# A change to a kernel

A Trainium2 kernel in raw Bass. Each change is traced through the code before it is run; then its result is given, and at the end why.

## The inputs

From the reference program:

~~~python
D_MODEL = 1024
BATCH = 1
SEQ = 256
DEPTH = 2
N_EVEN = (DEPTH + 1) // 2
N_ODD = DEPTH // 2
D_PLE = 256
D_FF = 2816
EPS = 1e-6
N_NORMS = 5
NEG_BIG = -1e30
F_MIN = 1e-6
LB_MAX = 0.999
A_HEADS = 8
A_HEAD_DIM = 64
A_WIDTH = A_HEADS * A_HEAD_DIM
A_CHUNK = 128
B_HEADS = 4
B_KEY_DIM = 128
B_VAL_DIM = 128
B_KW = B_HEADS * B_KEY_DIM
B_VW = B_HEADS * B_VAL_DIM
B_CHUNK = 64
EVEN_IN = 2 * A_WIDTH + 2 * B_KW + 2 * B_VW
EVEN_OUT = A_WIDTH + B_VW
C_HEADS = 8
C_NOPE = 128
C_ROPE = 64
C_V = 128
C_QK = C_NOPE + C_ROPE
Q_LORA = 384
KV_LORA = 256
ODD_IN = Q_LORA + KV_LORA + C_ROPE
ATTN_BLOCK = 128
ROPE_THETA = 10000.0
ATTN_SCALE = C_QK ** -0.5
DEPTH_2 = 1
ATTN_HEADS = 6
ATTN_HEAD_DIM = 64
ATTN_WIDTH = ATTN_HEADS * ATTN_HEAD_DIM
MOBA_BLOCK = 256
MOBA_TOPK = 3
MOBA_QUERY_CHUNK = 64
SSD_HEADS = 6
SSD_HEAD_DIM = 64
SSD_WIDTH = SSD_HEADS * SSD_HEAD_DIM
SSD_GROUPS = 2
SSD_STATE = 128
SSD_CONV = 4
SSD_CHUNK = 128
XBC_WIDTH = SSD_WIDTH + 2 * SSD_GROUPS * SSD_STATE
def setup_inputs(seed=0):
    out = dict(first_inputs(seed))
    for name, value in second_inputs(seed + 1).items():
        if name != "x":
            out[name + "_2"] = value
    return out
def setup_inputs(seed=0):
    import zlib
    import numpy as np
    out = dict(_drawn_inputs(seed))
    spreads = {}
    factors = {'gmlp_v_norm': 8.0,
     'gmlp_b_s': 8.0,
     'hgrn_out_norm': 8.0,
     'mla_q_a_norm': 8.0,
     'mla_kv_a_norm': 8.0,
     'mla_q_norm': 8.0,
     'mla_k_norm': 8.0,
     'conv_b_2': 7.12,
     'd_skip_2': 23.657,
     'ssd_norm_2': 15.111,
     'norm_ffn_2': 2.918,
     'norm_mix_2': 3.086,
     'dt_bias_2': 2.812,
     'a_log_2': 3.428,
     'pool_scale_2': 8.0}
    for name, (base, spread) in spreads.items():
        noise = np.random.default_rng([zlib.crc32(name.encode()), seed]).standard_normal(out[name].shape)
        drawn = base * np.exp(spread * noise) if base else spread * noise
        out[name] = __import__('jax').numpy.asarray(drawn.astype(out[name].dtype))
    for name, factor in factors.items():
        out[name] = (out[name] * factor).astype(out[name].dtype)
    return out
~~~

## The kernel

This version passes the check below. Parts that the changes do not touch are left out, as marked.

~~~python
import math
from contextlib import ExitStack
import concourse.bass as bass
from concourse import mybir
class Steps:
    def __init__(self, sem, names, calls=1):
        self.sem, self.names, self.calls, self.said = sem, names, calls, 0
    def after(self, name, call=0):
        return call * len(self.names) + self.names.index(name) + 1
    def done(self, instruction, name, call=0):
        self.said += 1
        assert self.said == self.after(name, call), (name, self.names[(self.said - 1) % len(self.names)])
        instruction.then_inc(self.sem, 1)
def build_block(nc, io, out):
    f32, f32r, i32 = mybir.dt.float32, mybir.dt.float32r, mybir.dt.int32
    ALU, ACT, AX = mybir.AluOpType, mybir.ActivationFunctionType, mybir.AxisListType
    P = 128
    T, D = io["x"].shape[1:]
    TT = T // P
    KT = D // P
    FF = io["ffn_w_gate"].shape[3]
    HC = 256
    NCH = FF // HC
    EPS = 1e-6
    assert T == 256 and D == 1024 and FF % HC == 0
    SLOT = 2048
    RING = 3
    FFN_SLOTS = 3 * NCH
    PLAN = ["ffn", "even", "ffn", "ple", "ffn", "mla", "ffn", "ple", "hybrid", "ffn"]
    SLOTS_OF = {"ffn": FFN_SLOTS, "even": 16, "ple": 5, "mla": 13, "hybrid": 16}
    base, total = [], 0
# ... lines 32 to 35 left out
    features_base, banks_so_far, calls_so_far = [], 0, 0
# ... lines 37 to 48 left out
    with ExitStack() as stack:
        def sb(name, shape, dt=f32):
            return stack.enter_context(nc.sbuf_tensor(name, shape, dt))
        def sem(name):
            return stack.enter_context(nc.semaphore(name))
        raw = sb("raw", [P, RING, SLOT])
        wh = sb("wh", [P, RING, SLOT], f32r)
        wl = sb("wl", [P, RING, SLOT], f32r)
        x = sb("x_rows", [P, TT, D])
        xn = sb("xn", [P, TT, D])
        hth = sb("hth", [P, KT, T], f32r)
        htl = sb("htl", [P, KT, T], f32r)
# ... lines 61 to 65 left out
        ident = sb("ident", [P, P])
# ... lines 67 to 72 left out
        mean_sq = sb("mean_sq", [P, TT])
        rstd = sb("rstd", [P, TT])
        minus_half = sb("minus_half", [P, 16])
# ... lines 76 to 86 left out
        pos_i = sb("pos_i", [P, TT], i32)
        lb = sb("lb", [P, 3, 4])
        arena = sb("arena", [P, 20552])
        ps = stack.enter_context(nc.psum_tensor("ps", [P, 8, 512], f32))
# ... lines 91 to 96 stand in the diff
        x_loaded = sem("x_loaded")
        params_loaded = sem("params_loaded")
        rows_loaded = sem("rows_loaded")
        ident_ready = sem("ident_ready")
# ... lines 101 to 107 left out
        rstd_ready = sem("rstd_ready")
        rows_ready = sem("rows_ready")
# ... lines 110 to 118 left out
        stored = sem("stored")
# ... lines 120 to 128 left out
        act_link, dve_link, pool_link = Chain(act_chain), Chain(dve_chain), Chain(pool_chain)
        def load_slot(sp, n, pieces):
            if n >= RING:
                sp.wait_ge(split_ready, n - RING + 1)
            assert len(pieces) == 2
            for dst, src in pieces:
                sp.dma_start(dst, src).then_inc(raw_loaded[n % RING], 16)
        def raw_view(n, k, w):
            return raw[:, n % RING, 0:k * w].rearrange("p (k n) -> p k n", k=k)
        width = [SLOT] * total
        for s, name in enumerate(PLAN):
            if name == "mla":
                width[base[s] + 2] = 8 * 192
                for j in (3, 6, 7, 8):
                    width[base[s] + j] = 3 * 384
            if name == "hybrid":
# ... lines 145 to 157 stand in the diff
              .then_inc(split_ready, 1)
        class Ahead:
            def __init__(self, split):
                self.split, self.n = split, 0
            def through(self, eng, n):
                while self.n <= min(n, total - 1):
                    self.split(eng, self.n)
                    self.n += 1
            def before(self, eng, n):
                self.through(eng, n + RING - 1)
        act_ahead, dve_ahead = Ahead(split_high), Ahead(split_low)
        def take_slot(pe, n):
            pe.wait_ge(split_ready, n + 1)
        def product(o, xh, xl, a, b, first, last):
            nc.tensor.matmul(o, xh, b, start=first, stop=False)
            nc.tensor.matmul(o, xh, a, start=False, stop=False)
            return nc.tensor.matmul(o, xl, a, start=False, stop=last)
        def by_rows(outs, k, n, kk, w, first, last, off=0, cols_n=None):
            c = cols_n or w
            a, b = wh[:, n % RING, kk * w + off:kk * w + off + c], wl[:, n % RING, kk * w + off:kk * w + off + c]
            for tt in range(TT):
                m = product(outs[tt], hth[:, k, tt * P:(tt + 1) * P], htl[:, k, tt * P:(tt + 1) * P], a, b, first, last)
            return m
        def by_columns(o, k, n, kk, w, off, first, last):
            c = kk * w + off
            a, b = wh[:, n % RING, c:c + P], wl[:, n % RING, c:c + P]
            nc.tensor.matmul(o, b, hth[:, k, :], start=first, stop=False)
            nc.tensor.matmul(o, a, hth[:, k, :], start=False, stop=False)
            return nc.tensor.matmul(o, a, htl[:, k, :], start=False, stop=last)
        def project_out(pe, s, c, n, by_halves=True, rest=None, order=(0, 1, 2, 3)):
            for j in range(4):
                take_slot(pe, n + j)
                turned_by(pe, s, c, j + 1)
                pieces = [(kk, half, tt) for kk in range(2) for half in range(2) for tt in range(TT)]
                if j == 3:
                    pieces.sort(key=lambda v: v[1] if by_halves else v[2])
                for i, (kk, half, tt) in enumerate(pieces):
                    k, at = 2 * order[j] + kk, kk * D + half * 512
                    m = product(bank(4 + 2 * tt + half), hth[:, k, tt * P:(tt + 1) * P], htl[:, k, tt * P:(tt + 1) * P],
                                wh[:, (n + j) % RING, at:at + 512], wl[:, (n + j) % RING, at:at + 512], j + kk == 0, j + kk == 4)
# ... lines 198 to 201 left out
                m.then_inc(weights_used, 1)
        def load_square(sp, n, w, order=(0, 1, 2, 3)):
# ... lines 204 to 212 left out
        def rows_product(pe, n, outs, first_of=None, halfway=None):
            for half in range(2):
# ... lines 215 to 219 left out
                m.then_inc(weights_used, 1)
                if half == 0 and halfway is not None:
                    halfway()
        def columns_product(pe, n, outs, w, first_of=None):
            for half in range(2):
                take_slot(pe, n + half)
                for kk in range(4):
                    if first_of is not None and kk % 2 == 0:
                        turned_by(pe, first_of, 0, 2 * half + kk // 2 + 1)
                    for j, o in enumerate(outs):
                        m = by_columns(o, 4 * half + kk, n + half, kk, w, j * P, half + kk == 0, half + kk == 4)
                m.then_inc(weights_used, 1)
        def turn_bank(b, n_k, src, to):
            for k in range(2 * b, min(2 * b + 2, n_k)):
                for tt in range(TT):
                    at = (k % 2) * T + tt * P
                    m = nc.tensor.transpose(ps[:, to, at:at + P], src[:, tt, k * P:(k + 1) * P], ident[:, :])
            m.then_inc(turned, 1)
        def turn_x(pe, s, b, to):
# ... lines 239 to 242 left out
            turn_bank(b, KT, x, to)
        def turn_act(act, s, c, n_k, gain=None, banks=(0, 1, 2, 3), dst=None, part=None, order=(0, 1, 2, 3)):
            dst = hth if dst is None else dst
            for i in range(*(part or (0, (n_k + 1) // 2))):
                b = order[i]
                act.wait_ge(turned, bank_base[s][c] + i + 1)
                for k in range(2 * b, min(2 * b + 2, n_k)):
                    o = (k % 2) * T
                    g = 1.0 if gain is None else cols[:, gain + k:gain + k + 1]
                    m = nc.scalar.activation(dst[:, k, :], ps[:, banks[b], o:o + T], ACT.Copy, scale=g)
                m.then_inc(cols_high, 1)
        def turn_dve(dve, s, c, n_k, gain=None, banks=(0, 1, 2, 3), dst=None, dst_h=None, part=None, order=(0, 1, 2, 3)):
            dst = htl if dst is None else dst
            dst_h = hth if dst_h is None else dst_h
            for i in range(*(part or (0, (n_k + 1) // 2))):
                b = order[i]
                dve.wait_ge(cols_high, bank_base[s][c] + i + 1)
                for k in range(2 * b, min(2 * b + 2, n_k)):
                    o = (k % 2) * T
                    g = 1.0 if gain is None else cols[:, gain + k:gain + k + 1]
                    m = nc.vector.scalar_tensor_tensor(out=dst[:, k, :], in0=ps[:, banks[b], o:o + T], scalar=g,
                                                       in1=dst_h[:, k, :].bitcast(f32), op0=ALU.mult, op1=ALU.subtract)
                m.then_inc(cols_low, 1)
# ... lines 266 to 272 stand in the diff
            if s == 0:
                act.wait_ge(x_loaded, 16 * TT)
            else:
                act.wait_ge(x_ready, 4 * s)
            for tt in range(TT):
                nc.scalar.activation(xn[:, tt, :], x[:, tt, :], ACT.Square, scale=1 / math.sqrt(D),
                                     accum_out=mean_sq[:, tt:tt + 1]).then_inc(sq_ready, 1)
        def norm_pool(pool, s):
            for tt in range(TT):
                pool.wait_ge(sq_ready, TT * s + tt + 1)
                pool_link(pool, nc.gpsimd.tensor_scalar(mean_sq[:, tt:tt + 1], mean_sq[:, tt:tt + 1], EPS, None, ALU.add))
# ... lines 284 to 292 stand in the diff
            rms(dve, s)
            for tt in range(TT):
                m = nc.vector.tensor_scalar(r_diag[:, tt, :], ident[:, :], rstd[:, tt:tt + 1], None, ALU.mult)
            m.then_inc(r_steps, 1)
# ... lines 297 to 305 left out
        def add_result(dve, s, scale):
            dve_ahead.before(dve, base[s] + SLOTS_OF[PLAN[s]] - 1)
            for half in range(2):
                if half == 0:
                    dve.wait_ge(half_ready, len([p for p in PLAN[:s] if p != "ple"]) + 1)
                else:
                    dve.wait_ge(weights_used, base[s] + SLOTS_OF[PLAN[s]])
                for tt in range(TT):
                    a = x[:, tt, half * 512:(half + 1) * 512]
                    nc.vector.scalar_tensor_tensor(out=a, in0=bank(4 + 2 * tt + half), scalar=scale, in1=a,
                                                   op0=ALU.mult, op1=ALU.add).then_inc(x_ready, 1)
        def ffn_load(sp, n, w_gate, w_up, w_down):
# ... lines 318 to 320 left out
            def gate_up(slot, half, c0):
                v = raw_view(slot, 4, 2 * HC)
                return [(v[:, :, 0:HC], g[:, 4 * half:4 * half + 4, bass.ds(c0, HC)]),
                        (v[:, :, HC:2 * HC], u[:, 4 * half:4 * half + 4, bass.ds(c0, HC)])]
            def down(slot, k0):
# ... lines 326 to 332 stand in the diff
                    pieces = gate_up(n + 2 + j, j, i * HC + HC) if j < 2 else down(n + 4, i * 2)
                    for dst, src in pieces:
                        sp.dma_start(dst, src).then_inc(raw_loaded[(n + 2 + j) % RING], 16)
            load_slot(sp, n + FFN_SLOTS - 1, down(n + FFN_SLOTS - 1, 2 * (NCH - 1)))
        def ffn_pe(pe, n, s, f):
            def gate_up(place, k, b=0):
                m = by_rows([bank(b), bank(b + 1)], k, place, k % 4, 2 * HC, k == 0, k == KT - 1)
                if k % 4 == 3:
                    m.then_inc(weights_used, 1)
            def down(place, first, last, halfway=None):
# ... lines 343 to 355 stand in the diff
                m.then_inc(weights_used, 1)
            def turn_product(b=2):
                for kk in range(2):
                    for tt in range(TT):
                        at = kk * T + tt * P
                        m = nc.tensor.transpose(ps[:, b, at:at + P], prod[:, tt, kk * P:(kk + 1) * P], ident[:, :])
                m.then_inc(prod_turned, 1)
            def chunk(c, first):
                for half in range(2):
                    pe.wait_ge(split_ready, c * 3 + (n + half))
                    for kk in range(4):
                        gate_up(n + 2 + half, 4 * half + kk)
                pe.wait_ge(prod_low, c + f * NCH)
                pe.wait_ge(split_ready, c * 3 + (n + 2))
                down(n + 4, first, False)
                pe.wait_ge(prod_ready, c + (f * NCH + 1))
                turn_product()
            turn_x(pe, s, 0, FFN_BANKS[0])
            turn_x(pe, s, 1, FFN_BANKS[1])
# ... lines 375 to 385 stand in the diff
                    turn_x(pe, s, 2, FFN_BANKS[2])
                    turn_x(pe, s, 3, FFN_BANKS[3])
            for half in range(2):
                take_slot(pe, n + 2 + half)
                for kk in range(4):
                    gate_up(n + 2 + half, 4 * half + kk, 2)
# ... lines 392 to 395 left out
            take_slot(pe, n + 4)
# ... lines 397 to 408 left out
            for half in range(2):
                take_slot(pe, n + 3 * c - 1 + half)
                for kk in range(4):
                    gate_up(n + 3 * c - 1 + half, 4 * half + kk)
            pe.wait_ge(prod_low, c + f * NCH)
            take_slot(pe, n + 3 * c + 1)
            down(n + 3 * c + 1, False, False, turn_last)
            pe.wait_ge(prod_low, (f + 1) * NCH)
            take_slot(pe, n + FFN_SLOTS - 1)
            down(n + FFN_SLOTS - 1, False, True)
        def ffn_act(act, n, s, f):
            def silu(used, b=0):
                act.wait_ge(weights_used, used)
                for tt in range(TT):
                    nc.scalar.activation(silu_g[:, tt, :], ps[:, b + tt, 0:HC], ACT.Silu, scale=rstd[:, tt:tt + 1]).then_inc(silu_ready, 1)
# ... lines 424 to 427 left out
            def split(c, j):
                r = (n + j) % RING
                act.wait_ge(raw_loaded[r], c * 32 + 32 * ((n + j) // RING + 1))
                act.wait_ge(weights_used, c * 3 + (n + j - RING + 1))
                nc.scalar.activation(wh[:, r, :], raw[:, r, :], ACT.Copy).then_inc(high_ready, 1)
# ... lines 433 to 455 left out
            if s + 1 in ple_of:
                turn_act(act, s + 1, 0, 2, dst=p_high, banks=(3,))
            act_ahead.before(act, n + FFN_SLOTS - 1)
        def ffn_dve(dve, n, s, f):
            def multiply(c, b=0):
                for tt in range(TT):
                    dve.wait_ge(silu_ready, c * TT + (f * NCH * TT + tt + 1))
                    m = nc.vector.scalar_tensor_tensor(out=prod[:, tt, :], in0=ps[:, b + tt, HC:2 * HC], scalar=rstd[:, tt:tt + 1],
                                                       in1=silu_g[:, tt, :], op0=ALU.mult, op1=ALU.mult)
                m.then_inc(prod_ready, 1)
            def low(c, b=2, to=prod_l, high=prod_h):
                dve.wait_ge(prod_high, c + (f * NCH + 1))
                nc.vector.tensor_tensor(to[:, :, :], bank(b).rearrange("p (k t) -> p k t", k=2),
                                        high[:, :, :].bitcast(f32), ALU.subtract).then_inc(prod_low, 1)
            def split(c, j):
                r = (n + j) % RING
                dve.wait_ge(high_ready, c * 3 + (n + j + 1))
                nc.vector.tensor_tensor(wl[:, r, :], raw[:, r, :], wh[:, r, :].bitcast(f32), ALU.subtract)\
                  .then_inc(split_ready, 1)
# ... lines 475 to 489 left out
            dve_ahead.n += 3 * (NCH - 3)
            dve_ahead.through(dve, n + FFN_SLOTS - 1)
            multiply(NCH - 1)
            dve_ahead.through(dve, n + FFN_SLOTS)
# ... lines 494 to 504 stand in the diff
        p_loaded = sem("p_loaded")
        tile_ready = sem("tile_ready")
        p_rows = arena[:, 0:TT * HC].rearrange("p (t n) -> p t n", t=TT)
        ple_sq = arena[:, 1024:1024 + TT * D].rearrange("p (t n) -> p t n", t=TT)
        gained = arena[:, 5120:5120 + TT * D].rearrange("p (t n) -> p t n", t=TT)
        ple_ms = arena[:, 4096:4096 + TT]
        ple_rs = arena[:, 4100:4100 + TT]
        gain_row = arena[:, 8192:8192 + D]
        ples = {s: PLAN[:s].count("ple") for s in range(len(PLAN))}
        ple_of = {s: ples[s] for s in range(len(PLAN)) if PLAN[s] == "ple"}
        def ple_fetch(act, l):
            act.dma_start(gain_row[:, :], io["norm_gains"][l, 4:5, :].partition_broadcast(P)).then_inc(gain_loaded, 16)
            act.dma_start(p_rows, io["p"][l, 0].rearrange("(t p) n -> p t n", p=P)).then_inc(p_loaded, 16)
        def ple_load(sp, s, l):
            n = base[s]
            v = io["ple_w_proj"][l].rearrange("(k p) n -> p k n", p=P)
            load_slot(sp, n, [(raw_view(n, 2, D)[:, j:j + 1, :], v[:, j:j + 1, :]) for j in range(2)])
            load_square(sp, n + 1, io["ple_w_gate"][l])
        PLE_BANKS = (4, 6, 5, 7)
        def ple_pe(pe, s, l):
            n = base[s]
# ... lines 526 to 528 left out
            take_slot(pe, n)
            for tt in range(TT):
                for kk in range(2):
                    for half in range(2):
                        c = kk * D + half * 512
                        m = product(bank(2 * tt + half), p_high[:, kk, tt * P:(tt + 1) * P], p_low[:, kk, tt * P:(tt + 1) * P],
                                    wh[:, n % RING, c:c + 512], wl[:, n % RING, c:c + 512], kk == 0, kk == 1)
# ... lines 536 to 538 left out
            m.then_inc(weights_used, 1)
            turned_by(pe, s, 1, 4)
            project_out(pe, s, 1, n + 1, by_halves=False)
        def ple_act(act, s, l):
            n = base[s]
# ... lines 544 to 548 left out
            for tt in range(TT):
                if tt == 0:
                    act.wait_ge(tile_ready, l + 1)
                else:
                    act.wait_ge(weights_used, n + 5)
                ple_gate.done(nc.scalar.activation(xn[:, tt, :], ps[:, 4 + 2 * tt:6 + 2 * tt, :], ACT.Sigmoid,
                                                   scale=rstd[:, tt:tt + 1]), f"sigmoid{tt}", l)
            for tt in range(TT):
                act.wait_ge(ple_vector.sem, ple_vector.after(f"product{tt}", l))
                ple_gate.done(nc.scalar.activation(ple_sq[:, tt, :], xn[:, tt, :], ACT.Square, scale=1 / math.sqrt(D),
                                                   accum_out=ple_ms[:, tt:tt + 1]), f"squares{tt}", l)
# ... lines 560 to 566 left out
        def ple_dve(dve, s, l):
# ... lines 568 to 571 left out
            for tt in range(TT):
# ... lines 573 to 576 left out
                nc.vector.tensor_tensor(gained[:, tt, :], xn[:, tt, :], gain_row[:, :], ALU.mult).then_inc(dve_chain, 1)
                dve_link.n += 1
            for tt in range(TT):
                dve.wait_ge(ple_rstd.sem, ple_rstd.after(f"rstd{tt}", l))
# ... lines 581 to 595 left out
        def scaled_rows(dst, b, func, w=512):
# ... lines 597 to 636 left out
        EV_PE = Steps(sem("even_pe"), ["w_turned", "scores0", "scores1", "keys_turned", "scores2", "scores3", "deltas", "mixed", "o"])
        EV_ACT = Steps(sem("even_act"), ["sigmoid", "log", "exp_km", "exp_mid", "exp_b", "exp_ke", "exp_gap", "exp_last", "v", "w_cols",
                                         "av", "u", "keys", "g", "o_copied", "o_squared"])
        EV_DVE = Steps(sem("even_dve"), ["f", "floor", "cum", "diff_mid", "diff_end", "diff_gap", "diff_last", "queries", "keys0",
                                         "decayed", "v_squares", "keys1", "v_normed", "gate", "states", "masked", "o_squares"])
        EV_POOL = Steps(sem("even_pool"), ["reset", "w_masked", "kd_zeros", "zeros", "v_rstd", "o_rstd"])
# ... lines 643 to 653 left out
        def even_pe(pe, s):
# ... lines 655 to 717 left out
            pe.wait_ge(rows_ready, TT * call_base[s][1] + 1)
# ... lines 719 to 721 left out
            def turn_rest():
                pe.wait_ge(rows_ready, TT * (call_base[s][1] + 1))
# ... lines 724 to 726 left out
        def even_act(act, s):
# ... lines 728 to 751 left out
            act.wait_ge(weights_used, n + 6)
# ... lines 753 to 756 left out
            act.wait_ge(weights_used, n + 8)
            EV_ACT.done(scaled_rows(e_av, 6, ACT.Gelu_apprx_tanh), "av")
            act_ahead.before(act, n + 9)
            act.wait_ge(weights_used, n + 10)
# ... lines 761 to 764 left out
            act.wait_ge(weights_used, n + 12)
# ... lines 766 to 795 left out
        def even_dve(dve, s):
# ... lines 797 to 801 left out
            dve.wait_ge(weights_used, n + 2)
# ... lines 803 to 832 left out
            dve.wait_ge(weights_used, n + 4)
# ... lines 834 to 884 left out
            m.then_inc(rows_ready, 1)
# ... lines 886 to 895 left out
            nc.vector.tensor_tensor(xn[:, :, 512:1024].rearrange("p t (h d) -> p t h d", h=H), o4, rs4, ALU.mult)\
              .then_inc(rows_ready, 1)
# ... lines 898 to 938 left out
        ML_PE = Steps(sem("mla_pe"), ["k_turned0", "k_rope_turned0", "q_turned0", "scores0", "scores1", "q_turned1", "k_turned1",
# ... lines 940 to 943 left out
        ML_ACT = Steps(sem("mla_act"), ["sin", "c0", "c_sq_q", "c1", "c_sq_kv", "q0", "q_sq0", "k0", "k_sq0", "v0", "v1", "k_sq1", "q1",
# ... lines 945 to 948 left out
        ML_DVE = Steps(sem("mla_dve"), ["angles", "k_rotated", "q_rope0", "q_squares0", "k_squares0", "k_scaled0", "k_rope0", "k1",
# ... lines 950 to 954 left out
        ML_POOL = Steps(sem("mla_pool"), ["causal", "c_rstd_q", "c_rstd_kv", "q_rstd0", "k_rstd0", "q_rstd1", "k_rstd1", "q_rstd2",
# ... lines 956 to 974 left out
        def mla_pe(pe, s):
# ... lines 976 to 990 left out
            m.then_inc(weights_used, 1)
            def q_product(c, place):
# ... lines 993 to 996 left out
                m.then_inc(weights_used, 1)
            def kv_product(c, place, b):
# ... lines 999 to 1004 left out
                m.then_inc(weights_used, 1)
# ... lines 1006 to 1014 left out
            def turn_k(g, banks, rope_bank):
                after_dve(f"k_scaled{g}")
                for h in range(4 * g, 4 * g + 4):
                    for tt in range(TT):
                        at = (h % 2) * T + tt * P
# ... lines 1020 to 1027 left out
                for j in range(2):
                    for tt in range(TT):
                        at = j * T + tt * P
# ... lines 1031 to 1033 left out
            def turn_q(c, nope_banks, rope_bank):
                after_act(f"q{c + len(nope_banks) - 1}")
                for i, b in enumerate(nope_banks):
                    for j in range(2):
                        for tt in range(TT):
                            at = j * T + tt * P
                            nc.tensor.transpose(ps[:, b, at:at + P], m_q[:, tt, 2 * (c + i) + j, 0:NOPE], ident[:, :])
                after_dve(f"q_rope{c + len(nope_banks) - 1}")
                for i in range(len(nope_banks)):
                    for tt in range(TT):
                        at = i * T + tt * P
# ... lines 1045 to 1073 left out
            def out_product(h, half):
# ... lines 1075 to 1079 left out
                at = (h % 2) * D + half * 512
# ... lines 1081 to 1085 left out
                if h % 2 == 1 and half == 1:
                    m.then_inc(weights_used, 1)
# ... lines 1088 to 1124 left out
        def mla_act(act, s):
# ... lines 1126 to 1133 left out
            act.wait_ge(weights_used, n + 2)
            ML_ACT.done(scaled_rows(m_c[:, :, 0:512], 4, ACT.Copy), "c0")
            turn_act(act, s, 1, 5, QA, banks=(0, 1, 6), part=(0, 2))
            def c_squares(j, a, b, name):
                for tt in range(TT):
                    m = nc.scalar.activation(m_sq[j][:, tt, 0:b - a], m_c[:, tt, a:b], ACT.Square,
                                             scale=1 / math.sqrt(b - a), accum_out=m_css[:, TT * j + tt:TT * j + tt + 1])
# ... lines 1141 to 1144 left out
            act.wait_ge(weights_used, n + 3)
# ... lines 1146 to 1153 left out
            def q_rows(c):
                act.wait_ge(weights_used, n + 4 if c == 0 else n + 6 + c)
# ... lines 1156 to 1172 left out
            act.wait_ge(weights_used, n + 5)
# ... lines 1174 to 1182 left out
            act.wait_ge(weights_used, n + 6)
# ... lines 1184 to 1192 left out
            def k_cols(g, b0, b1):
                after_pe(f"k_turned{g}")
                for j, b in enumerate((b0, b1)):
                    m = nc.scalar.activation(m_kt[:, 4 * g + 2 * j:4 * g + 2 * j + 2, :].rearrange("p h t -> p (h t)"), bank(b), ACT.Copy,
                                             scale=cols[:, KN:KN + 1])
                ML_ACT.done(m, f"k_cols{g}")
            def q_cols(c, b):
                after_pe(f"q_turned{min(c, 2)}")
                ML_ACT.done(nc.scalar.activation(m_qt[:, 2 * c:2 * c + 2, :].rearrange("p h t -> p (h t)"), bank(b), ACT.Copy,
                                                 scale=cols[:, QN:QN + 1]), f"q_cols{c}")
# ... lines 1203 to 1266 left out
        def mla_dve(dve, s):
# ... lines 1268 to 1283 left out
            rest, part = 2 * math.pi, 6.28125
            for _ in range(3):
                dve_link(dve, nc.vector.scalar_tensor_tensor(out=m_ang, in0=m_n, scalar=-part, in1=m_ang, op0=ALU.mult, op1=ALU.add))
                rest -= part
                part = math.ldexp(round(math.ldexp(rest, 20)), -20) if _ == 0 else rest
# ... lines 1289 to 1373 left out
            dve.wait_ge(weights_used, n + 6)
# ... lines 1375 to 1445 left out
        HY_PE = Steps(sem("hyb_pe"), ["p_turned", "xs_turned", "cumulated", "cb_pool", "qk_turned", "state", "pool_turned", "k_turned",
                                      "y"])
        HY_ACT = Steps(sem("hyb_act"), ["ea", "p_rows", "conv", "u2", "silu_z", "xs_rows", "exp_dt", "u0", "decay", "exp_acum",
                                        "qk_cols", "u1", "pool_high", "k_cols"])
        HY_DVE = Steps(sem("hyb_dve"), ["xa", "xb", "conv", "dt_raw", "abs", "tail", "diff", "da", "xdt", "acum", "decay", "xw",
                                        "scores", "state", "pool_low", "y_diag", "y_off"])
        HY_POOL = Steps(sem("hyb_pool"), ["tri", "counts", "causal", "y_rstd"])
        pw_loaded = sem("pool_w_loaded")
        HA_PE = Steps(sem("hyb_attn_pe"), ["scores0", "scores1", "turned0", "scores2", "output0", "turned1", "scores3", "output1",
                                           "turned2", "scores4", "rows_turned0", "output2", "turned3", "scores5", "output3",
                                           "turned4", "rows_turned1", "output4", "turned5", "output5", "ssd_turned", "rest_turned"])
        HA_ACT = Steps(sem("hyb_attn_act"), ["probs0", "columns0", "probs1", "columns1", "probs2", "columns2", "row_high0", "probs3",
                                             "columns3", "probs4", "columns4", "row_high1", "probs5", "columns5", "ssd_high",
                                             "rest_high"])
        HA_DVE = Steps(sem("hyb_attn_dve"), ["max0", "max1", "max2", "rows0", "max3", "rows1", "y_squares", "max4", "row_low0", "rows2",
# ... lines 1461 to 1472 left out
        def hybrid_pe(pe, s):
# ... lines 1474 to 1480 left out
            for half in range(2):
# ... lines 1482 to 1484 left out
                m.then_inc(weights_used, 1)
# ... lines 1486 to 1529 left out
            def turn_qk(ks, banks, name):
                for i, k in enumerate(ks):
                    for tt in range(TT):
                        at = (i % 2) * T + tt * P
                        m = nc.tensor.transpose(ps[:, banks[i // 2], at:at + P], h_u[:, tt, k * P:(k + 1) * P], ident[:, :])
                HY_PE.done(m, name)
            def turn_rows(ks, b):
                for i, k in enumerate(ks):
                    for tt in range(TT):
                        at = (i % 2) * T + tt * P
# ... lines 1540 to 1563 left out
            OUT_PLACE = {k: n + 12 + OUT_ORDER.index(k // 2) for k in range(KT)}
            def out_piece(k, half):
                at, r = (k % 2) * D + half * 512, OUT_PLACE[k] % RING
# ... lines 1567 to 1594 left out
            def attn_rows(j):
                pe.wait_ge(HA_DVE.sem, HA_DVE.after(f"rows{2 * j + 1}"))
                for tt in range(TT):
                    at = T + tt * P
# ... lines 1599 to 1617 left out
            out_piece(7, 1).then_inc(weights_used, 1)
# ... lines 1619 to 1633 left out
            out_piece(1, 1).then_inc(weights_used, 1)
# ... lines 1635 to 1641 left out
            m.then_inc(weights_used, 1)
# ... lines 1643 to 1649 left out
            m.then_inc(weights_used, 1)
        def hybrid_act(act, s):
# ... lines 1652 to 1656 left out
            act.wait_ge(weights_used, n + 6)
# ... lines 1658 to 1666 left out
            act.wait_ge(weights_used, n + 8)
# ... lines 1668 to 1676 left out
            act.wait_ge(weights_used, n + 10)
# ... lines 1678 to 1685 left out
            act.wait_ge(weights_used, n + 12)
# ... lines 1687 to 1744 left out
        def hybrid_dve(dve, s):
# ... lines 1746 to 1766 left out
            dve.wait_ge(weights_used, n + 2)
# ... lines 1768 to 1773 left out
            dve.wait_ge(weights_used, n + 4)
# ... lines 1775 to 1790 left out
            src = h_p
            for g in range(4):
                dst, w = h_sum[g % 2], 2 ** g
# ... lines 1794 to 1798 left out
                src = dst
# ... lines 1800 to 1901 left out
            HA_DVE.done(nc.vector.tensor_tensor(xn[:, :, 384:768].rearrange("p t (g d) -> p t g d", g=SG),
# ... lines 1903 to 1910 left out
            add_result(dve, s, 1.0)
# ... lines 1912 to 1916 left out
        PARAM_ROWS = [(rows_a, GAINS, io["norm_gains"].rearrange("l n (k p) -> (l n k) p", p=P)),
# ... lines 1918 to 1927 left out
        def load_rows(q, which):
            for dst, at, v in which:
                q.dma_start(dst[at:at + v.shape[0], :], v).then_inc(rows_loaded, 16)
        def load_repeated(q):
            q.dma_start(pos_i[:, :], io["positions"].rearrange("o (t p) -> p (o t)", p=P),
                        allow_slow_non_contiguous=True).then_inc(params_loaded, 16)
            for dst, v in ((vnorm[:, :], io["gmlp_v_norm"].rearrange("o h d -> o (h d)")), (onorm[:, :], io["hgrn_out_norm"]),
                           (qk_norm[:, 0, :], io["mla_q_norm"][:, P:]), (qk_norm[:, 1, :], io["mla_k_norm"][:, P:]),
                           (ssd_gain[:, :], io["ssd_norm_2"]), (pool_gain[:, :], io["pool_scale_2"]), (dt_bias[:, :], io["dt_bias_2"]),
# ... lines 1937 to 1955 stand in the diff
                    even_load(sp, s)
                if name == "mla":
                    mla_load(sp, s)
                if name == "hybrid":
# ... lines 1960 to 1962 left out
                if name == "ffn":
                    if f < 4:
                        l, j = divmod(f, 2)
                        ffn_load(sp, n, io["ffn_w_gate"][l, j], io["ffn_w_up"][l, j], io["ffn_w_down"][l, j])
# ... lines 1967 to 1976 stand in the diff
            nc.gpsimd.affine_select(out=ident[:, :], in_=ident[:, :], compare_op=ALU.not_equal, fill=1.0, base=0,
                                    pattern=[[-1, P]], channel_multiplier=1).then_inc(ident_ready, 1)
            pool_link(pool, nc.gpsimd.memset(minus_half[:, :], -0.5))
            for j in range(32):
# ... lines 1981 to 1989 stand in the diff
                    mla_pool(pool, s)
                if name == "hybrid":
# ... lines 1992 to 2001 stand in the diff
            act.wait_ge(cols_ready, 2)
            act.wait_ge(lb_steps, 1)
            nc.scalar.activation(lb[:, 1, :], lb[:, 0, :], ACT.Exp).then_inc(lb_steps, 1)
            for s, name in enumerate(PLAN):
# ... lines 2006 to 2012 left out
                    ple_act(act, s, ples[s])
                if name == "ffn":
                    if s == len(PLAN) - 1:
                        act.wait_ge(x_ready, 4 * s)
# ... lines 2017 to 2023 stand in the diff
            dve.wait_ge(consts_ready, 2)
            nc.vector.tensor_tensor(lb[:, 0, :], cols[:, LB:LB + 4], cols[:, LB:LB + 4], ALU.subtract).then_inc(lb_steps, 1)
            dve.wait_ge(lb_steps, 2)
            dve_link(dve, nc.vector.reciprocal(lb[:, 2, :], lb[:, 1, :]))
            dve_link(dve, nc.vector.tensor_tensor(lb[:, 2, :], lb[:, 2, :], lb[:, 1, :], ALU.mult))
            dve_link(dve, nc.vector.tensor_tensor(lb[:, 0, :], lb[:, 2, :], lb[:, 2, :], ALU.subtract))
            dve_link(dve, nc.vector.tensor_scalar(lb[:, 0, :], lb[:, 0, :], 0.0, 0.999, ALU.max, ALU.min))
            dve_link(dve, nc.vector.tensor_scalar(lb[:, 1, :], lb[:, 0, :], -1.0, 1.0, ALU.mult, ALU.add))
            for s, name in enumerate(PLAN):
# ... lines 2033 to 2040 left out
                if name == "ple":
                    ple_dve(dve, s, ples[s])
                if name == "ffn":
                    ffn_dve(dve, base[s], s, fs[s])
# ... lines 2045 to 2052 stand in the diff
            for s, name in enumerate(PLAN):
                if name == "even":
                    even_pe(pe, s)
                if name == "mla":
                    mla_pe(pe, s)
# ... lines 2058 to 2061 left out
                if name == "ffn":
                    ffn_pe(pe, base[s], s, fs[s])
# ... lines 2064 to 2068 left out
def kernel(**inputs):
# ... lines 2070 to 2074 left out
    for name in INPUTS:
        a = np.ascontiguousarray(inputs[name])
        arrays["in_" + name] = a
        io[name] = nc.dram_tensor("in_" + name, a.shape, mybir.dt.from_np(a.dtype), kind="ExternalInput").ap()
# ... lines 2079 to 2082 left out
~~~

## The check

Each version is built for the chip and then run in the instruction-level simulator with its race detector on. The run must end, and the outputs must be finite and agree with the reference within bounds. A version can fail by a data race, a semaphore race, a deadlock, NaN or inf, wrong values, a read of memory that it has not written, or a refusal by the build. The simulator fills memory that was never written with NaN and refuses most reads of bytes that still belong to an earlier tile.

## Change 1, to the kernel above

~~~diff
--- before.py
+++ after.py
@@ -91,6 +91,9 @@
         def bank(b, w=512):
             return ps[:, b, 0:w]
         raw_loaded = [sem(f"raw_loaded{r}") for r in range(RING)]
+        first_loaded = sem("first_loaded")
+        first_high = sem("first_high")
+        first_low = sem("first_low")
         high_ready = sem("high_ready")
         split_ready = sem("split_ready")
         weights_used = sem("weights_used")
@@ -145,13 +148,27 @@
                 for j in range(2):
                     width[base[s] + 2 + j] = 4 * 384
                     width[base[s] + 4 + j] = 4 * 262
+        def first_part(t, n, j):
+            return t[:, n, j * SLOT // 2:(j + 1) * SLOT // 2]
         def split_high(act, n):
+            if n < 2:
+                act.wait_ge(first_loaded, 32 * (n + 1))
+                nc.scalar.activation(first_part(wh, n, 0), first_part(raw, n, 0), ACT.Copy).then_inc(first_high, 1)
+                act.wait_ge(raw_loaded[n], 32)
+                nc.scalar.activation(first_part(wh, n, 1), first_part(raw, n, 1), ACT.Copy).then_inc(high_ready, 1)
+                return
             act.wait_ge(raw_loaded[n % RING], 32 * (n // RING + 1))
             if n >= RING:
                 act.wait_ge(weights_used, n - RING + 1)
             nc.scalar.activation(wh[:, n % RING, 0:width[n]], raw[:, n % RING, 0:width[n]], ACT.Copy)\
               .then_inc(high_ready, 1)
         def split_low(dve, n):
+            if n < 2:
+                for j, (ready, done) in enumerate(((first_high, first_low), (high_ready, split_ready))):
+                    dve.wait_ge(ready, n + 1)
+                    nc.vector.tensor_tensor(first_part(wl, n, j), first_part(raw, n, j), first_part(wh, n, j).bitcast(f32),
+                                            ALU.subtract).then_inc(done, 1)
+                return
             dve.wait_ge(high_ready, n + 1)
             nc.vector.tensor_tensor(wl[:, n % RING, 0:width[n]], raw[:, n % RING, 0:width[n]],
                                     wh[:, n % RING, 0:width[n]].bitcast(f32), ALU.subtract)\
@@ -266,7 +283,13 @@
         def turned_by(pe, s, c, banks_n):
             pe.wait_ge(cols_low, bank_base[s][c] + banks_n)
         def norm_act(act, s, gain, banks=(0, 1, 2, 3)):
-            if gain is not None:
+            if s == 0:
+                turn_act(act, s, 0, KT, gain, banks, part=(0, 1))
+                act_ahead.through(act, 0)
+                turn_act(act, s, 0, KT, gain, banks, part=(1, 3))
+                act_ahead.through(act, 1)
+                turn_act(act, s, 0, KT, gain, banks, part=(3, 4))
+            elif gain is not None:
                 turn_act(act, s, 0, KT, gain, banks, part=(0, 2))
                 act_ahead.through(act, base[s] + 1)
                 turn_act(act, s, 0, KT, gain, banks, part=(2, 4))
@@ -284,9 +307,16 @@
                 nc.gpsimd.tensor_tensor(rstd[:, tt:tt + 1], mean_sq[:, tt:tt + 1], minus_half[:, 0:1], ALU.pow)\
                   .then_inc(rstd_ready, 1)
         def norm_dve(dve, s, gain, banks=(0, 1, 2, 3)):
-            turn_dve(dve, s, 0, KT, gain, banks, part=(0, 2))
-            dve_ahead.through(dve, base[s] + 1)
-            turn_dve(dve, s, 0, KT, gain, banks, part=(2, 4))
+            if s == 0:
+                turn_dve(dve, s, 0, KT, gain, banks, part=(0, 1))
+                dve_ahead.through(dve, 0)
+                turn_dve(dve, s, 0, KT, gain, banks, part=(1, 3))
+                dve_ahead.through(dve, 1)
+                turn_dve(dve, s, 0, KT, gain, banks, part=(3, 4))
+            else:
+                turn_dve(dve, s, 0, KT, gain, banks, part=(0, 2))
+                dve_ahead.through(dve, base[s] + 1)
+                turn_dve(dve, s, 0, KT, gain, banks, part=(2, 4))
         def rms(eng, s):
             eng.wait_ge(rstd_ready, TT * (s + 1))
         def rms_diagonals(dve, s, r):
@@ -326,7 +356,14 @@
                 v = raw_view(slot, 2, D)
                 return [(v[:, j:j + 1, :], d[:, bass.ds(k0 + j, 1), :]) for j in range(2)]
             for j in range(2):
-                load_slot(sp, n + j, gate_up(n + j, j, 0))
+                if n == 0:
+                    for i, (part, loaded) in enumerate(((slice(0, 2), first_loaded), (slice(2, 4), raw_loaded[j]))):
+                        for dst, src in gate_up(j, j, 0):
+                            sp.dma_start(dst[:, part, :], src[:, part, :]).then_inc(loaded, 16)
+                else:
+                    load_slot(sp, n + j, gate_up(n + j, j, 0))
+            if n == 0:
+                sp.wait_ge(raw_loaded[0], 32)
             with sp.Fori(0, NCH - 1) as i:
                 for j in range(3):
                     sp.wait_ge(split_ready, i * 3 + (n + 2 + j - RING + 1))
@@ -343,13 +380,15 @@
                 h, l = (last_h, last_l) if last else (prod_h, prod_l)
                 pieces = [(kk, tt, half) for kk in range(2) for tt in range(TT) for half in range(2)]
                 if last:
-                    pieces.sort(key=lambda v: v[2])
+                    pieces.sort(key=lambda v: (v[1], v[2]) if s == FINAL else v[2])
                 for i, (kk, tt, half) in enumerate(pieces):
                     at = kk * D + half * 512
                     m = product(bank(4 + 2 * tt + half), h[:, kk, tt * P:(tt + 1) * P], l[:, kk, tt * P:(tt + 1) * P],
                                 wh[:, place % RING, at:at + 512], wl[:, place % RING, at:at + 512],
                                 first and kk == 0, last and kk == 1)
-                    if last and i == 3:
+                    if last and s == FINAL and i in (3, 5):
+                        m.then_inc(final_ready, 1)
+                    elif last and i == 3:
                         m.then_inc(half_ready, 1)
                     if halfway is not None and i == 3:
                         halfway()
@@ -375,11 +414,14 @@
             if s == 0:
                 turn_x(pe, s, 2, FFN_BANKS[2])
                 turn_x(pe, s, 3, FFN_BANKS[3])
-            take_slot(pe, n)
             for b in range(4):
+                if s == 0 and b % 2 == 0:
+                    for _ in range(8 if b == 0 else 0):
+                        nc.tensor.transpose(ps[:, 7, 0:P], ident[:, :], ident[:, :])
+                    pe.wait_ge(first_low, b // 2 + 1)
+                elif b in (0, 2) or s == 0:
+                    take_slot(pe, n + b // 2)
                 turned_by(pe, s, 0, b + 1)
-                if b == 2:
-                    take_slot(pe, n + 1)
                 for k in (2 * b, 2 * b + 1):
                     gate_up(n + b // 2, k)
                 if b == 0 and s > 0:
@@ -494,11 +536,19 @@
             low(NCH - 1, to=last_l, high=last_h)
             if s + 1 in ple_of:
                 turn_dve(dve, s + 1, 0, 2, dst=p_low, dst_h=p_high, banks=(3,))
-            add_result(dve, s, 0.5 if f < 4 else 1.0)
+            if s != FINAL:
+                add_result(dve, s, 0.5 if f < 4 else 1.0)
         FFN_BANKS = (2, 3, 4, 6)
         last_h, last_l = hth[:, KT - 2:KT, :], htl[:, KT - 2:KT, :]
         FFN_GAIN = [GAINS, GAINS + 2 * KT, GAINS + 5 * KT, GAINS + 7 * KT, FFN2]
         fs = {s: PLAN[:s].count("ffn") for s in range(len(PLAN))}
+        FINAL = len(PLAN) - 1
+        final_ready = sem("final_ready")
+        FIN_DVE = Steps(sem("final_dve"), ["sum0", "sum1a", "sum1b"])
+        FIN_ACT = Steps(sem("final_act"), ["square0", "square1a", "square1b"])
+        FIN_POOL = Steps(sem("final_pool"), ["rstd0", "rstd1"])
+        final_sq = arena[:, 1024:1024 + TT * D].rearrange("p (t n) -> p t n", t=TT)
+        last_sq = arena[:, 4096:4097]
         ple_gate = Steps(sem("ple_act"), ["sigmoid0", "sigmoid1", "squares0", "squares1"], 2)
         ple_vector = Steps(sem("ple_dve"), ["product0", "product1"], 2)
         ple_rstd = Steps(sem("ple_pool"), ["rstd0", "rstd1"], 2)
@@ -1937,19 +1987,44 @@
                            (a_log[:, :], io["a_log_2"]), (d_skip[:, :], io["d_skip_2"])):
                 q.dma_start(dst, v.partition_broadcast(P)).then_inc(params_loaded, 16)
         ROWS_DMAS, PARAM_DMAS = len(PARAM_ROWS), 10
+        HD = D // 2
         def final_dve(dve):
-            last = len(PLAN)
+            n = base[FINAL] + FFN_SLOTS
+            def normed(tt, o, rstd_of):
+                dve.wait_ge(FIN_POOL.sem, FIN_POOL.after(rstd_of))
+                nc.vector.scalar_tensor_tensor(out=xn[:, tt, o], in0=x[:, tt, o], scalar=rstd[:, tt:tt + 1],
+                                               in1=gain_row[:, o], op0=ALU.mult, op1=ALU.mult).then_inc(rows_ready, 1)
+            dve.wait_ge(final_ready, 1)
+            FIN_DVE.done(nc.vector.tensor_tensor(x[:, 0, :], x[:, 0, :], ps[:, 4:6, :], ALU.add), "sum0")
+            dve.wait_ge(final_ready, 2)
+            FIN_DVE.done(nc.vector.tensor_tensor(x[:, 1, 0:HD], x[:, 1, 0:HD], bank(6), ALU.add), "sum1a")
+            dve.wait_ge(weights_used, n)
+            FIN_DVE.done(nc.vector.tensor_tensor(x[:, 1, HD:D], x[:, 1, HD:D], bank(7), ALU.add), "sum1b")
+            dve.wait_ge(FIN_DVE.sem, FIN_DVE.after("sum1b"))
             dve.wait_ge(gain_loaded, 16 * (PLAN.count("ple") + 1))
-            for tt in range(TT):
-                dve.wait_ge(rstd_ready, TT * last + tt + 1)
-                nc.vector.scalar_tensor_tensor(out=xn[:, tt, :], in0=x[:, tt, :], scalar=rstd[:, tt:tt + 1],
-                                               in1=gain_row[:, :], op0=ALU.mult, op1=ALU.mult).then_inc(rows_ready, 1)
+            normed(0, slice(0, D), "rstd0")
+            normed(1, slice(0, HD), "rstd1")
+            normed(1, slice(HD, D), "rstd1")
+        def final_act(act):
+            for tt, o, at, name in ((0, slice(0, D), mean_sq[:, 0:1], "0"), (1, slice(0, HD), mean_sq[:, 1:2], "1a"),
+                                    (1, slice(HD, D), last_sq, "1b")):
+                act.wait_ge(FIN_DVE.sem, FIN_DVE.after("sum" + name))
+                FIN_ACT.done(nc.scalar.activation(final_sq[:, tt, o], x[:, tt, o], ACT.Square, scale=1 / math.sqrt(D), accum_out=at),
+                             "square" + name)
+        def final_pool(pool):
+            for tt, name in ((0, "0"), (1, "1a")):
+                v = mean_sq[:, tt:tt + 1]
+                pool.wait_ge(FIN_ACT.sem, FIN_ACT.after("square" + name))
+                pool_link(pool, nc.gpsimd.tensor_scalar(v, v, EPS, None, ALU.add))
+                if tt == 1:
+                    pool.wait_ge(FIN_ACT.sem, FIN_ACT.after("square1b"))
+                    pool_link(pool, nc.gpsimd.tensor_tensor(v, v, last_sq, ALU.add))
+                FIN_POOL.done(nc.gpsimd.tensor_tensor(rstd[:, tt:tt + 1], v, minus_half[:, 0:1], ALU.pow), f"rstd{tt}")
         block = stack.enter_context(nc.Block())
         @block.sync
         def _(sp):
             for tt in range(TT):
                 sp.dma_start(x[:, tt, :], io["x"][0, tt * P:(tt + 1) * P, :]).then_inc(x_loaded, 16)
-            load_rows(sp, PARAM_ROWS[6:])
             for s, name in enumerate(PLAN):
                 n, f = base[s], fs[s]
                 if name == "even":
@@ -1967,10 +2042,10 @@
                     else:
                         gu = io["w_gate_up_2"][0]
                         ffn_load(sp, n, gu[:, 0:FF], gu[:, FF:2 * FF], io["w_down_2"][0])
-            for tt in range(TT):
-                sp.wait_ge(rows_ready, TT * calls_so_far + tt + 1)
-                sp.dma_start(out[0, tt * P:(tt + 1) * P, :], xn[:, tt, :]).then_inc(stored, 16)
-            sp.wait_ge(stored, 16 * TT)
+            for i, (tt, o) in enumerate(((0, slice(0, D)), (1, slice(0, HD)), (1, slice(HD, D)))):
+                sp.wait_ge(rows_ready, TT * calls_so_far + i + 1)
+                sp.dma_start(out[0, tt * P:(tt + 1) * P, o], xn[:, tt, o]).then_inc(stored, 16)
+            sp.wait_ge(stored, 16 * 3)
         @block.gpsimd
         def _(pool):
             pool_link(pool, nc.gpsimd.memset(ident[:, :], 0.0))
@@ -1981,9 +2056,10 @@
                 m = nc.gpsimd.memset(inv_freq[:, j:j + 1], 10000.0 ** (-2 * j / 64))
             m.then_inc(consts_ready, 1)
             nc.gpsimd.memset(ones[:, :], 1.0).then_inc(consts_ready, 1)
-            load_repeated(pool)
             for s, name in enumerate(PLAN):
                 norm_pool(pool, s)
+                if s == 0:
+                    load_repeated(pool)
                 if name == "even":
                     even_pool(pool, s)
                 if name == "mla":
@@ -1992,10 +2068,10 @@
                     hybrid_pool(pool, s)
                 if name == "ple":
                     ple_pool(pool, s, ples[s])
-            norm_pool(pool, len(PLAN))
+            final_pool(pool)
         @block.scalar
         def _(act):
-            load_rows(act, PARAM_ROWS[0:6])
+            load_rows(act, PARAM_ROWS)
             act.wait_ge(cols_turned, 1)
             nc.scalar.activation(cols[:, :], ps[:, 3, 0:ROWS_A], ACT.Copy).then_inc(cols_ready, 1)
             nc.scalar.activation(conv_cols[:, :], ps[:, 3, P:P + ROWS_B], ACT.Copy).then_inc(cols_ready, 1)
@@ -2017,7 +2093,7 @@
                         act.dma_start(gain_row[:, :], io["norm_final_2"].rearrange("(o n) -> o n", o=1).partition_broadcast(P))\
                            .then_inc(gain_loaded, 16)
                     ffn_act(act, base[s], s, fs[s])
-            norm_act(act, len(PLAN), None)
+            final_act(act)
         @block.vector
         def _(dve):
             dve.wait_ge(cols_ready, 2)
@@ -2045,8 +2121,10 @@
             final_dve(dve)
         @block.tensor
         def _(pe):
+            pe.wait_ge(ident_ready, 1)
+            for _ in range(24):
+                nc.tensor.transpose(ps[:, 7, 0:P], ident[:, :], ident[:, :])
             pe.wait_ge(rows_loaded, 16 * ROWS_DMAS)
-            pe.wait_ge(ident_ready, 1)
             nc.tensor.transpose(ps[:, 3, 0:ROWS_A], rows_a[0:ROWS_A, :], ident[0:ROWS_A, 0:ROWS_A])
             nc.tensor.transpose(ps[:, 3, P:P + ROWS_B], rows_b[0:ROWS_B, :], ident[0:ROWS_B, 0:ROWS_B]).then_inc(cols_turned, 1)
             pe.wait_ge(cols_ready, 2)
~~~

### Trace

1. Inventory, in diff order.
- New semaphores `first_loaded`, `first_high`, `first_low`.
- `split_high`/`split_low`: slots 0 and 1 are split in two 1024-column parts of `raw`, `wh`, `wl`.
- `norm_act`/`norm_dve`: for s=0 the turned banks go 1, 2, 1, with the splits of slots 0 and 1 between them.
- `ffn_load`: for n=0 each slot takes four DMAs, two on `first_loaded` and two on `raw_loaded[j]`; then a wait on `raw_loaded[0]`.
- `down`: new piece order for FINAL, with `final_ready` replacing `half_ready`.
- `ffn_pe`: 8 dummy transposes into bank 7; waits on `first_low` or `take_slot`.
- `ffn_dve`: no `add_result` for FINAL. New FIN_* steps, `final_sq`, `last_sq`.
- `final_dve`'s body, `final_act`, `final_pool` are new; the store is in three pieces.
- All `PARAM_ROWS` are loaded from ACT; `load_repeated` moves behind the first `norm_pool`.
- 24 dummy transposes go into bank 7 at the start of PE.

2. Part geometry. `raw_view(slot, 4, 2*HC)` is 4 rows of 512 columns. `part` slice(0,2) covers columns 0..1023, and `first_part(t, n, 0)` is also 0..1023. Slice(2,4) is 1024..2047, which is `first_part` 1. Gate and up pieces both lie in each row, so a part needs both of its DMAs: 32 counts.

3. Loads by hand, n=0. The SP loop issues, with no wait between:
- j=0, i=0: two DMAs into slot 0 part 0, `first_loaded` +16 each.
- j=0, i=1: two DMAs into slot 0 part 1, `raw_loaded[0]`.
- j=1, i=0: two DMAs into slot 1 part 0, `first_loaded` +16 each.
- j=1, i=1: two on `raw_loaded[1]`.
The only added wait, `sp.wait_ge(raw_loaded[0], 32)`, stands after the j loop. So four DMAs, worth 64 counts, can be in flight on `first_loaded` together.

4. Question: does `act.wait_ge(first_loaded, 32 * (n + 1))` identify slot 0's data for n=0? It asks for 32 of a possible 64. The Trainium skill's page on DMA bandwidth and descriptors states that a DMA's 16 counts come from engines finishing independently, that completion is not FIFO per issuing engine, and that a wait on a semaphore shared by two in-flight DMAs can pass before the earlier one has landed. For example, slot 0's two DMAs may have given 14 and 16, and slot 1's first two counts bring 32. ACT then runs `first_part(raw, 0, 0)` Copy over bytes not yet landed.

5. Search for something that closes step 4. ACT at this point has waited on `x_loaded` inside `norm_act`'s uses or `turned`, but those order x, not the weights. `raw_loaded[0]` is waited on only after the first Copy. DVE follows `first_high`, which follows that Copy, and PE follows `first_low`. SP has no wait before j=1's issue. Nothing makes slot 1's DMAs depend on slot 0's completion. The wait for n=1 asks for 64, the full total, and is sound; the n=0 wait is not. By contrast the old code keeps one `raw_loaded` per ring slot and always waits for its full sum.

6. Remaining waits of the split. For n=0,1, ACT increments `first_high` to 1, 2 and `high_ready` to 1, 2; DVE waits for `n + 1` on each and increments `first_low` and `split_ready` once per slot. PE at b=0 waits `first_low` 1, b=1 `take_slot(0)` → 1, b=2 `first_low` 2, b=3 `take_slot(1)` → 2. The totals match later counts, since `split_ready` still gains one per slot. No loop: PE turns all four banks before b=0, and ACT and DVE take parts in the same order.

7. Loop of loads. Trip i=0, j=0 goes to slot 2 and waits `split_ready` ≥ 0; j=1 goes to slot 3 on ring 0 and waits ≥ 1, and split 0 reads both parts of raw before that count. A middle trip i=4, j=0 waits 12, and the last, i=9, waits 27 for j=0: unchanged.

8. Bank 7 dummies. 24 transposes read `ident` after `pe.wait_ge(ident_ready, 1)`. The eight more precede the first `gate_up`, and the first `down` into bank 7 uses `first`. No printed reader uses bank 7 then, and the TensorE page says matmuls complete in program order.

9. FINAL `down`. Sorted by (tt, half): i=0..3 finish tt=0 (banks 4, 5), i=5 finishes bank 6, i=7 bank 7. `final_ready` becomes 1, 2, then `weights_used` reaches n. DVE reads 4:6 after 1, bank 6 after 2, bank 7 after the last. The read never meets the bank being written. `half_ready` loses only the count whose `add_result` also went.

10. Does `x[:, 0, :]` against `ps[:, 4:6, :]` build? The old Sigmoid pairs `xn[:, tt, :]` with a two-bank `ps` view on ACT; both are 1024 elements, contiguous. Whether the VectorE builder accepts the same pairing in two inputs is not visible, so no fault is claimed.

11. Final statistics. ACT squares follow sum0, sum1a, sum1b; `final_sq` covers arena 1024..3071 and `last_sq` is 4096, disjoint. `last_sq` is written by "square1b" before Pool reads it. EPS is added once to the 1a sum. `normed` waits for `rstd0`/`rstd1`; the DVE self-read of `x` is covered by its wait on "sum1b". `rows_ready` rises by three in DVE order and SP waits for 1, 2, 3 above the base; `stored` waits for all 48.

12. Moved loads. `rows_loaded` is still waited for at `16 * ROWS_DMAS`, the full sum, so the issuer does not matter. `load_repeated` keeps its ten increments; its consumers' waits are partly left out.

13. Weighing. The ending, the PE waits and the moved loads hold on the printed lines. The n=0 wait on `first_loaded` is ambiguous from the first weight slot on: increments of slot 1's DMAs can meet it. The stale `raw` read is its consequence, so a semaphore race is the expected first report, with a data race as the nearest alternative name.

Verdict before the run: it fails with a semaphore race (chance of passing: 8 in 100).

### Result

The version failed with a semaphore race.

~~~text
SemaphoreRace: Activation (I-831) waits for semaphore $103 first_loaded >= 32, which can be met by SP (I-54) (incremented it to 16), SP (I-55) (incremented it to 32) and also by SP (I-58) (incremented it to 48), SP (I-59) (incremented it to 64): on hardware the wait may pass after either.
~~~

## Trying a fix

Step 4 found this fault. Activation (I-831) is slot 0's wait on `first_loaded`; SP (I-54) and (I-55) are slot 0's DMAs, reaching 16 and 32, and SP (I-58) and (I-59) are slot 1's, reaching 48 and 64. Each slot needs its own count; no wait on SP is then required.

~~~diff
--- before.py
+++ after.py
@@ -92,5 +92,5 @@
             return ps[:, b, 0:w]
         raw_loaded = [sem(f"raw_loaded{r}") for r in range(RING)]
-        first_loaded = sem("first_loaded")
+        first_loaded = [sem(f"first_loaded{j}") for j in range(2)]
         first_high = sem("first_high")
         first_low = sem("first_low")
@@ -153,5 +153,5 @@
         def split_high(act, n):
             if n < 2:
-                act.wait_ge(first_loaded, 32 * (n + 1))
+                act.wait_ge(first_loaded[n], 32)
                 nc.scalar.activation(first_part(wh, n, 0), first_part(raw, n, 0), ACT.Copy).then_inc(first_high, 1)
                 act.wait_ge(raw_loaded[n], 32)
@@ -358,5 +358,5 @@
             for j in range(2):
                 if n == 0:
-                    for i, (part, loaded) in enumerate(((slice(0, 2), first_loaded), (slice(2, 4), raw_loaded[j]))):
+                    for i, (part, loaded) in enumerate(((slice(0, 2), first_loaded[j]), (slice(2, 4), raw_loaded[j]))):
                         for dst, src in gate_up(j, j, 0):
                             sp.dma_start(dst[:, part, :], src[:, part, :]).then_inc(loaded, 16)
~~~

Each of the two semaphores receives exactly two increments of 16, and ACT waits for the full 32, so no other slot's DMA can meet the wait. The issue order and all later counts stay the same. The patch takes one more semaphore, a small risk. The larger risk is a fault that the stop at I-831 hid, in the final steps or the moved parameter loads, whose consumers are partly left out. Chance of passing: 83 in 100.

The patched version passed the check.

The pass confirms that one semaphore per slot removes the reported race, and that nothing behind it fails the check; the patched version was not run on a chip. The patch cures the fault without adding order: both slots' loads can still be in flight together, and every part of the change stays. It costs one more semaphore. A wait on SP for the first 32 counts of `first_loaded`, before slot 1's DMAs are issued, would also order the increments, but would hold those loads back until slot 0's first part had landed.

## Why change 1 failed

The deciding rule is settled by order: on a semaphore that DMAs increment, an increment that a wait did not count is safe only when ordered after the wait or after the increments that it counted. The DMA page of the Trainium skill gives the chip's side: ACT could copy stale bytes of `raw` into `wh` (not run). Before the change, a ring slot's `raw_loaded` got its next increments only after `load_slot` or the load loop had waited on `split_ready`.

The trace in hindsight. The forecast was right, and by the right cause: steps 3 and 4 decided it. Step 5's side remark that ACT has waited "on `x_loaded` inside `norm_act`'s uses or `turned`" holds only for `turned`. In `norm_act` the line `act.wait_ge(x_loaded, 16 * TT)` stands after the `turn_act` and `act_ahead.through` calls, so at slot 0's first Copy ACT has passed only the first wait on `turned` there (`part=(0, 1)`). The conclusion of the step survives. Step 10's open doubt about `ps[:, 4:6, :]` is settled for the check, since the patched version keeps that operand and passes. Step 12 leaned on left-out lines for the consumers of `load_repeated`.

To carry over. When a load is split and its pieces for several slots share a new semaphore, check that each wait asks for the full sum of all DMAs that can be in flight on it; a partial sum is safe only where each increment that it does not count is ordered after the wait or after the increments that it counts. One semaphore per slot, or a wait for the earlier DMAs before the next issue, gives that.
